# A change to a kernel

A Trainium2 kernel in raw Bass. Each change is traced through the code before it is run; then its result is given, and at the end why.

## The inputs

From the reference program:

~~~python
D_MODEL = 1024
BATCH = 1
SEQ = 512
DEPTH = 1
MEM_LEN = 256
GROUP_WIDTH = D_MODEL // 2
D_MIX = 3 * GROUP_WIDTH
LRU_HEADS = 8
LRU_BLOCK = GROUP_WIDTH // LRU_HEADS
CONV_WIDTH = 4
LRU_C = 8.0
DIFF_HEADS = 4
DIFF_HEAD_DIM = GROUP_WIDTH // DIFF_HEADS
DIFF_QK_DIM = DIFF_HEAD_DIM // 2
MEM_HEADS = 4
MEM_HEAD_DIM = GROUP_WIDTH // MEM_HEADS
Q_BLOCK = 128
N_GROUPS = 4
EXPERTS_PER_GROUP = 8
N_EXPERTS = N_GROUPS * EXPERTS_PER_GROUP
TOP_K = 2
D_EXPERT = 256
EPS = 1e-6
LRU_X_OFF = 0
LRU_G_OFF = LRU_X_OFF + GROUP_WIDTH
DIFF_Q_OFF = LRU_G_OFF + GROUP_WIDTH
DIFF_K_OFF = DIFF_Q_OFF + GROUP_WIDTH
DIFF_V_OFF = DIFF_K_OFF + GROUP_WIDTH
MEM_Q_OFF = DIFF_V_OFF + GROUP_WIDTH
D_IN_PROJ = MEM_Q_OFF + GROUP_WIDTH
kernel_name = 'hymba_rglru_diffattn_hiermoe'
~~~

The reference program's inputs, by name, type and shape:

~~~text
x: float32 [1, 512, 1024]
mem: float32 [1, 256, 1024]
norm1_g: float32 [1, 1024]
w_in: float32 [1, 1024, 3072]
conv_w: float32 [1, 4, 512]
conv_b: float32 [1, 512]
rg_wa: float32 [1, 8, 64, 64]
rg_ba: float32 [1, 512]
rg_wx: float32 [1, 8, 64, 64]
rg_bx: float32 [1, 512]
rg_lambda: float32 [1, 512]
dq_norm_g: float32 [1, 64]
dk_norm_g: float32 [1, 64]
lambda_q1: float32 [1, 64]
lambda_k1: float32 [1, 64]
lambda_q2: float32 [1, 64]
lambda_k2: float32 [1, 64]
diff_head_norm_g: float32 [1, 128]
mem_norm_g: float32 [1024]
w_mem_kv: float32 [1, 1024, 1024]
mq_norm_g: float32 [1, 128]
mk_norm_g: float32 [1, 128]
w_out: float32 [1, 1536, 1024]
norm2_g: float32 [1, 1024]
w_router_group: float32 [1, 1024, 4]
b_router_group: float32 [1, 4]
w_router_expert: float32 [1, 1024, 32]
b_router_expert: float32 [1, 32]
w_expert_gate: float32 [1, 32, 1024, 256]
w_expert_up: float32 [1, 32, 1024, 256]
w_expert_down: float32 [1, 32, 256, 1024]
~~~

## The kernel

This version passes the check below. Parts that the changes do not touch are left out, as marked.

~~~python
from contextlib import ExitStack
import concourse.bass as bass
from concourse import mybir
P = 128
D = 1024
KT = D // P
S = 512
TB = S // P
M = 256
MB = M // P
GW = 512
NF = GW // P
CONV = 4
# ... lines 14 to 16 left out
HD = 128
NG, NE_G = 4, 8
NE = NG * NE_G
FE = 256
EPS = 1e-6
LAM_INIT = 0.2
CAP = 64
ROUNDS = S // CAP
NR = NG + NE
BIG = 2048.0
NEG = -1e30
# ... lines 28 to 34 stand in the diff
ACT = mybir.ActivationFunctionType
AX = mybir.AxisListType.X
INS = ['x', 'mem', 'norm1_g', 'w_in', 'conv_w', 'conv_b', 'rg_wa', 'rg_ba', 'rg_wx', 'rg_bx', 'rg_lambda',
       'dq_norm_g', 'dk_norm_g', 'lambda_q1', 'lambda_k1', 'lambda_q2', 'lambda_k2', 'diff_head_norm_g',
       'mem_norm_g', 'w_mem_kv', 'mq_norm_g', 'mk_norm_g', 'w_out', 'norm2_g',
       'w_router_group', 'b_router_group', 'w_router_expert', 'b_router_expert',
       'w_expert_gate', 'w_expert_up', 'w_expert_down']
def build(nc, a, out):
    tb, mb = range(TB), range(MB)
    mem_units = [(b, hp) for b in tb for hp in range(2)]
    diff_units = [(b, h) for b in tb for h in range(NF)]
    in_order = (2, 3, 4, 5, 0, 1)
    per_head = ('mk', 'mq', 'k', 'q')
    def order_of_work():
# ... lines 49 to 62 left out
        early = [('mk', 0), ('mk', 1), ('mq', 0), ('mq', 1), ('mq', 2), ('mq', 3), ('mv', 0), ('mv', 1)]
# ... lines 64 to 121 left out
    PA = number(tiles)
# ... lines 123 to 148 left out
    PT = number(turns)
# ... lines 150 to 154 left out
    nm = len(mem_units)
    with ExitStack() as ctx:
        def sb(name, shape, dt=F32):
            return ctx.enter_context(nc.sbuf_tensor(name, shape, dt))
        def sem(name):
            return ctx.enter_context(nc.semaphore(name))
        pa = [ctx.enter_context(nc.psum_tensor(f"pa{i}", [P, 512], F32)) for i in range(2)]
        pt = [ctx.enter_context(nc.psum_tensor(f"pt{i}", [P, 512], F32)) for i in range(2)]
        ps = [ctx.enter_context(nc.psum_tensor(f"ps{i}", [P, 512], F32)) for i in range(2)]
        po = [ctx.enter_context(nc.psum_tensor(f"po{i}", [P, 512], F32)) for i in range(2)]
        xn_dram = nc.dram_tensor("xn_scratch", (S, D), F32, kind="Internal").ap()
# ... lines 166 to 182 stand in the diff
        mem_sb = area[:, 3, :].rearrange("p (t d) -> p t d", t=2)
        xs = area[:, 2, :].rearrange("p (t d) -> p t d", t=2)
        k_t, q_t, v_sb = lru[:, 0], lru[:, 1], lru[:, 2]
        e_sb = area[:, 3, :].rearrange("p (u c n) -> p u c n", u=2, c=2)
# ... lines 187 to 199 stand in the diff
        tri = sb("tri", [P, P])
        cmask = sb("cmask", [P, P])
        gates_w = sb("gates_w", [P, 2, NF, P])
        rows = sb("rows", [P, P])
        cols = sb("cols", [P, P])
        gain_in = sb("gain_in", [P, 3, KT])
        lam4 = sb("lam4", [P, 4, QK_DIM])
        lam_s = sb("lam_s", [P, 4])
        wr = sb("wr", [P, KT, NR])
        wr_g = sb("wr_g", [P, KT, NG])
        wr_e = sb("wr_e", [P, KT, NE])
        br = sb("br", [P, NR])
        sp = sb("sp", [P, 10, NF])
# ... lines 213 to 219 left out
        idx_i = sb("idx_i", [P, CAP], I32)
        iota_s = sb("iota_s", [P, CAP])
# ... lines 222 to 225 left out
        def table(*shape):
            n = 1
            for x in shape:
                n *= x
            o = spare[0]
            spare[0] += n
            names = "abcd"[0:len(shape)]
            return memq[:, o:o + n].rearrange(f"p ({' '.join(names)}) -> p {' '.join(names)}",
                                              **{c: x for c, x in zip(names, shape)})
        rt = table(12, TB, 8)
# ... lines 236 to 242 stand in the diff
        idx = sb("idx", [P, UN, 1], U32)
        idy = sb("idy", [P, UN, 1], U32)
# ... lines 245 to 250 stand in the diff
        s_mem = sem("s_mem")
        s_x = [sem(f"s_x{b}") for b in tb]
        s_par = sem("s_par")
        s_g1 = sem("s_g1")
# ... lines 255 to 261 stand in the diff
        pa_done, pt_done, ps_done = sem("pa_done"), sem("pt_done"), sem("ps_done")
        cols_ready = sem("cols_ready")
        in_sum, in_rstd, in_scaled, in_feat = sem("in_sum"), sem("in_rstd"), sem("in_scaled"), sem("in_feat")
        abs_ready, sp_exp, sp_ready, lam_sum, lam_exp, lam_ready = (
            sem(n) for n in ("abs_ready", "sp_exp", "sp_ready", "lam_sum", "lam_exp", "lam_ready"))
        xpad_ready, xc_ready, gelu_ready, sig_ready, a_ready = (
            sem(n) for n in ("xpad_ready", "xc_ready", "gelu_ready", "sig_ready", "a_ready"))
        b2_ready, b_ready, lru_ready = sem("b2_ready"), sem("b_ready"), sem("lru_ready")
        sq_ready, ss_ready, rstd_ready, sc_ready, feat_ready = (
            sem(n) for n in ("sq_ready", "ss_ready", "rstd_ready", "sc_ready", "feat_ready"))
        copied = sem("copied")
        mem_nb, mem_exp, diff_nb, diff_exp, p_ready, pt_ready, pv_done = (
            sem(n) for n in ("mem_nb", "mem_exp", "diff_nb", "diff_exp", "p_ready", "pt_ready", "pv_done"))
        wo_added, x1_stored, sum2, rstd2, scaled2, x2_ready, logits_ready = (
            sem(n) for n in ("wo_added", "x1_stored", "sum2", "rstd2", "scaled2", "x2_ready", "logits_ready"))
        wr_ready, r_exp_in, r_exp_out, sel_ready, cum_read, nr_ready = (
            sem(n) for n in ("wr_ready", "r_exp_in", "r_exp_out", "sel_ready", "cum_read", "nr_ready"))
        xg_loaded = [sem(f"xg_loaded{g}") for g in range(3)]
        res_in = [[sem(f"res_in{b}_{c}") for c in range(2)] for b in tb]
        res_added, out_stored, all_scattered = sem("res_added"), sem("out_stored"), sem("all_scattered")
        carried = [sem("gather_carried"), sem("scatter_carried")]
        xn_stored = [sem(f"xn_stored{b}") for b in tb]
        oh_ready, tab_done, tab_ready = sem("oh_ready"), sem("tab_done"), sem("tab_ready")
# ... lines 285 to 292 stand in the diff
            if k[0] == 'lx':
                return xpad_ready, k[1] + 1
            if k[0] == 'lg':
                return gelu_ready, k[1] + 1
            if k in CP:
# ... lines 298 to 327 left out
        wg_v = a['w_expert_gate'][0].rearrange("e (p k) f -> e p (k f)", k=KT)
        wu_v = a['w_expert_up'][0].rearrange("e (p k) f -> e p (k f)", k=KT)
        wd_v = a['w_expert_down'][0].rearrange("e (p j) n -> e p (j n)", j=2)
# ... lines 331 to 335 left out
        def slot_of(j):
            return (NCH + j) % RING
        def expert_gu(j):
            return ring[:, slot_of(j), 0:2 * KT * FE].rearrange("p (w k f) -> p w k f", w=2, k=KT)
        def expert_d(j):
            return ring[:, slot_of(j), 2 * KT * FE:SLOT].rearrange("p (j n) -> p j n", j=2)
        full = (NE - 3) // UN
        left = NE - full * UN
        def bodies(eng, body):
            for j in range(UN):
                body(j, j, j == 0, False)
            with eng.Fori(1, full) as i:
                e_iter[0] = i
                for j in range(UN):
                    body(i * UN + j, j, False, False)
            for j in range(left):
                body(full * UN + j, j % UN, False, j == left - 1)
        e_iter = [0]
        def all_rounds(eng, round_):
            round_(0)
            eng.wait_ge(nr_ready, 1)
            rounds = eng.value_load(nr_i[0:1, 0:1], min_val=0, max_val=ROUNDS)
# ... lines 358 to 363 stand in the diff
            x_v = a['x'][0].rearrange("(t p) d -> t p d", p=P)
            for b in tb:
                sync.dma_start(x_sb[:, b, :], x_v[b]).then_inc(s_x[b], 16)
                if b == 0:
                    sync.dma_start(gain_in[:, 1, :], a['norm1_g'][0].rearrange("(p k) -> p k", k=KT)).then_inc(s_g1, 16)
            sync.dma_start(chunk('lx'), w_in_v[:, :, 0:512]).then_inc(chunk_in[0], 16)
            o = 0
            for src in (a['conv_w'][0].rearrange("j (f p) -> (j f) p", p=P),
                        a['conv_b'].rearrange("o (f p) -> (o f) p", p=P), a['rg_ba'].rearrange("o (f p) -> (o f) p", p=P),
                        a['rg_bx'].rearrange("o (f p) -> (o f) p", p=P), a['rg_lambda'].rearrange("o (f p) -> (o f) p", p=P)):
                n = src.shape[0]
                sync.dma_start(rows[o:o + n, :], src).then_inc(s_rows, 16)
                o += n
            for c, src in ((C_DQ, a['dq_norm_g']), (C_DK, a['dk_norm_g'])):
                for h in range(2):
                    sync.dma_start(rows[c:c + 1, 64 * h:64 * h + 64], src).then_inc(s_rows, 16)
            for c, src in ((C_DH, a['diff_head_norm_g']), (C_MQ, a['mq_norm_g']), (C_MK, a['mk_norm_g'])):
                sync.dma_start(rows[c:c + 1, :], src).then_inc(s_rows, 16)
            sync.dma_start(mem_sb, a['mem'][0].rearrange("(t p) d -> p t d", p=P)).then_inc(s_mem, 16)
            sync.dma_start(gain_in[:, 0, :], a['mem_norm_g'].rearrange("(p k) -> p k", k=KT)).then_inc(s_par, 16)
            sync.dma_start(gain_in[:, 2, :], a['norm2_g'][0].rearrange("(p k) -> p k", k=KT)).then_inc(s_par, 16)
            sync.dma_start(wr_g[:, :, :], a['w_router_group'][0].rearrange("(p k) g -> p k g", k=KT)).then_inc(s_par, 16)
            sync.dma_start(wr_e[:, :, :], a['w_router_expert'][0].rearrange("(p k) g -> p k g", k=KT)).then_inc(s_par, 16)
            sync.dma_start(br[:, 0:NG], a['b_router_group'].to_broadcast([P, NG])).then_inc(s_par, 16)
            sync.dma_start(br[:, NG:NR], a['b_router_expert'].to_broadcast([P, NE])).then_inc(s_par, 16)
            for n, w in enumerate(('lambda_q1', 'lambda_k1', 'lambda_q2', 'lambda_k2')):
                sync.dma_start(lam4[:, n, :], a[w].to_broadcast([P, QK_DIM])).then_inc(s_par, 16)
            for c, name in enumerate(chunks):
                if c == 0:
                    continue
                if c >= RING:
                    sync.wait_ge(pa_done, chunk_end(c - RING))
                if name in col_of:
                    src = w_in_v[:, :, col_of[name]:col_of[name] + 512]
                elif name in ('mk', 'mv'):
                    o = 0 if name == 'mk' else 512
                    src = w_kv_v[:, :, o:o + 512]
# ... lines 401 to 417 stand in the diff
                for c in range(2):
                    sync.dma_start(res[:, b, c, :], y_v[c, b]).then_inc(res_in[b][c], 16)
            o_v = out[0].rearrange("(t p) d -> t p d", p=P)
            for b in tb:
                sync.wait_ge(res_added, b + 1)
# ... lines 423 to 425 left out
        def _(pool):
            steps = [0]
            def link(ins):
                steps[0] += 1
                ins.then_inc(pool_step, 1)
                pool.wait_ge(pool_step, steps[0])
            link(pool.memset(half_neg[:, :], -0.5))
            link(pool.memset(ident[:, :], 0.0))
            pool.affine_select(out=ident[:, :], in_=ident[:, :], compare_op=ALU.not_equal, fill=1.0,
# ... lines 435 to 473 left out
            for b in tb:
                pool.wait_ge(xn_stored[b], 16)
# ... lines 476 to 478 left out
            def gather(n, j):
# ... lines 480 to 483 left out
                pool.indirect_dma_start(
                    out=xg[0:CAP, g, :], out_offset=None, in_=xn_dram,
                    in_offset=bass.IndirectOffsetOnAxis(ap=idx[0:CAP, j, :], axis=0),
                    bounds_check=S - 1, oob_is_err=False).then_inc(xg_loaded[g], 16)
            def scatter(n, j, u):
                pool.wait_ge(y_copied0, n + 1)
                pool.wait_ge(y_copied1, n + 1)
                carry_waits(n, 1)
                pool.indirect_dma_start(
                    out=y_dram, out_offset=bass.IndirectOffsetOnAxis(ap=idy[0:CAP, j, :], axis=0),
                    in_=y_sb[:, u, :], in_offset=None,
                    bounds_check=2 * S - 1, oob_is_err=False).then_inc(scattered[u], 16)
            def round_(r):
# ... lines 497 to 499 left out
                def expert(e, j, first, last):
                    if not isinstance(e, int) or e + 2 < NE:
                        gather(r * NE + e + 2, (j + 2) % UN)
                    if not first:
                        scatter(r * NE + e - 1, (j - 1) % UN, (j - 1) % 2)
# ... lines 505 to 508 left out
            for u in range(2):
                pool.wait_ge(scattered[u], rounds * (8 * NE))
                pool.tensor_tensor(carrier[0:1, 2 + u:3 + u], half_neg[0:1, 0:1], half_neg[0:1, 0:1], ALU.mult).then_inc(all_scattered, 1)
        @block.scalar
        def _(act_e):
            steps = [0]
            def link(ins):
                steps[0] += 1
                ins.then_inc(act_step, 1)
                act_e.wait_ge(act_step, steps[0])
            def row_squares(n):
                rb = in_order[n]
                if rb >= MB:
                    act_e.wait_ge(s_x[rb - MB], 16)
                    src = x_sb[:, rb - MB, :]
                else:
                    act_e.wait_ge(s_mem, 16)
                    src = mem_sb[:, rb, :]
# ... lines 527 to 535 left out
            def features(k):
# ... lines 537 to 543 left out
                src = pt[PT[k] % 2][:, :].rearrange("p (h t) -> p h t", h=NF)
                sc_ = 1.0 if kind == 'ym' else cols[:, gain_of[kind]:gain_of[kind] + 1]
                act_e.activation(dst[:, :, b * P:(b + 1) * P], src, ACT.Copy, scale=sc_).then_inc(feat_ready, 1)
            def probs(k, n):
                i = PB[k]
                act_e.wait_ge(pt_done, PT[k] + 1)
                if i >= 2:
                    act_e.wait_ge(pv_done, i - 1)
                act_e.activation(p_t[:, i % 2, 0:n], pt[PT[k] % 2][:, 0:n], ACT.Copy).then_inc(pt_ready, 1)
            def tile(k):
                act_e.wait_ge(pa_done, PA[k] + 1)
                src = pa[PA[k] % 2][:, :]
                if k[0] == 'lx':
# ... lines 557 to 559 left out
                    act_e.activation(xpad[:, f % 2, CONV - 1:CONV - 1 + S], src, ACT.Copy).then_inc(xpad_ready, 1)
                elif k[0] == 'lg':
                    act_e.activation(y_t[:, k[1], :], src, ACT.Gelu_apprx_tanh).then_inc(gelu_ready, 1)
                elif k in SM:
                    square(k, src, (pa_done, PA[k] + 1))
                elif k in CP:
                    dst = (mv if k[0] == 'mv' else v_sb)[:, k[1], :]
                    act_e.activation(dst, src, ACT.Copy).then_inc(copied, 1)
            def gate(g, f):
# ... lines 569 to 572 left out
                act_e.activation(dst, ps[n % 2][:, :], ACT.Sigmoid, bias=cols[:, c:c + 1]).then_inc(sig_ready, 1)
            def decay():
                act_e.wait_ge(sp_ready, 1)
                act_e.wait_ge(sig_ready, 2 * NF)
# ... lines 577 to 582 left out
            def mem_exps(u):
                act_e.wait_ge(mem_nb, u + 1)
                if u == 0:
                    act_e.wait_ge(lru_ready, NF)
# ... lines 587 to 592 left out
            def diff_exps(u):
                b, h = diff_units[u]
                n = (b + 1) * P
                for c in range(2):
                    act_e.wait_ge(diff_nb, 2 * u + c + 1)
                    if c == 0:
                        act_e.wait_ge(pt_done, PT[('dt', u - 2) if u >= 2 else ('mt', nm - 2 + u)] + 1)
# ... lines 600 to 603 left out
            def row_squares2(b):
# ... lines 605 to 607 left out
                act_e.activation(cnt[:, 15:16], st_in[:, 0, n:n + 1], ACT.Copy).then_inc(sum2, 1)
            act_e.wait_ge(pads_ready, 1)
            for k in plan:
# ... lines 611 to 635 left out
                if k[0] == 'dt':
                    probs(k, (diff_units[k[1]][0] + 1) * P)
                if k[0] == 'dv':
                    b, h = diff_units[k[1]]
                    if h == NF - 1:
                        square(('yd', b), po[(TB + b) % 2][:, :], (pv_done, nm + k[1] + 1))
                if k[0] == 'xs':
                    row_squares2(k[1])
                if k[0] == 'x2':
                    act_e.wait_ge(scaled2, k[1] + 1)
                    act_e.dma_start(n_v[k[1]], xs2[:, k[1] % 2, :]).then_inc(xn_stored[k[1]], 16)
            act_e.wait_ge(r_exp_in, 1)
# ... lines 648 to 660 stand in the diff
                act_e.wait_ge(y_done, n + 1)
# ... lines 662 to 668 stand in the diff
        def _(pe):
            def bank(banks, uses, freed, k):
                n = uses[k]
                if n >= 2:
                    pe.wait_ge(*freed(n - 2))
                return banks[n % 2]
            def transposes(k, parts, done=pt_done):
                dst = bank(pt, PT, pt_freed, k)
                for src, o in parts:
                    last = pe.transpose(dst[0:src.shape[1], o:o + src.shape[0]], src, ident[0:src.shape[0], 0:src.shape[0]])
                last.then_inc(done, 1)
            def row_turn(n):
                v = xs[:, n % 2, :].rearrange("q (p k) -> q k p", k=KT)
# ... lines 682 to 684 left out
            def tokens(b):
                return slice(M + b * P, M + (b + 1) * P)
            def project(k):
# ... lines 688 to 691 left out
                if name[:2] == 'wo':
                    c, (b, half) = int(name[2]), k[1]
                    y = y_t[:, NF:2 * NF, :] if c == 2 else y_t[:, 0:NF, :]
                    if c == 0:
                        pe.wait_ge(lru_ready, NF)
# ... lines 697 to 706 left out
                for i, (x, y) in enumerate(pairs):
                    last = pe.matmul(dst[:, :], x, y, start=(i == 0), stop=(i == len(pairs) - 1))
                last.then_inc(pa_done, 1)
# ... lines 710 to 717 left out
            def mem_scores(u):
# ... lines 719 to 722 left out
                for i in range(2):
                    last = pe.matmul(dst[:, i * M:(i + 1) * M], mq_t[:, 2 * hp + i, b * P:(b + 1) * P], mk_t[:, 2 * hp + i, :],
                                     start=True, stop=True)
                last.then_inc(ps_done, 1)
            def mem_values(u):
# ... lines 728 to 733 left out
                for i in range(2):
                    h = 2 * hp + i
                    for t in mb:
                        last = pe.matmul(po[b % 2][:, h * HD:(h + 1) * HD], p_t[:, u % 2, (2 * i + t) * P:(2 * i + t + 1) * P],
                                         mv[:, t, h * HD:(h + 1) * HD], start=(t == 0), stop=(t == MB - 1))
                last.then_inc(pv_done, 1)
# ... lines 740 to 748 left out
            def diff_values(u):
# ... lines 750 to 754 left out
                pe.wait_ge(pt_ready, nm + u + 1)
                for t in range(b + 1):
                    last = pe.matmul(po[(TB + b) % 2][:, h * HD:(h + 1) * HD], p_t[:, (nm + u) % 2, t * P:(t + 1) * P],
                                     v_sb[:, t, h * HD:(h + 1) * HD], start=(t == 0), stop=(t == b))
                last.then_inc(pv_done, 1)
# ... lines 760 to 764 left out
            def logits(b):
                pe.wait_ge(x2_ready, 2 * b + 2)
                dst = bank(ps, PS, ps_freed, ('lo', b))
                for i in range(KT):
                    last = pe.matmul(dst[:, 0:NR], x2_t[:, b % 2, i, :], wr[:, i, :], start=(i == 0), stop=(i == KT - 1))
                last.then_inc(ps_done, 1)
            pe.wait_ge(consts, 1)
            for k in plan:
# ... lines 773 to 794 left out
                if k[0] == 'dt':
                    pe.wait_ge(p_ready, k[1] + 1)
                    transposes(k, [(e_sb[:, k[1] % 2, 0, i * P:(i + 1) * P], i * P) for i in range(diff_units[k[1]][0] + 1)])
# ... lines 798 to 806 left out
            for b in tb:
                dst = bank(ps, PS, ps_freed, ('cum', b))
                for c in range(b + 1):
                    last = pe.matmul(dst[:, 0:NE], tri[:, :] if c == b else ones[:, :], sel[:, c, :], start=(c == 0), stop=(c == b))
                last.then_inc(ps_done, 1)
            dst = bank(ps, PS, ps_freed, ('cnt', 0))
# ... lines 813 to 880 stand in the diff
            steps = [0]
            def link(ins):
                steps[0] += 1
                ins.then_inc(dve_step, 1)
                dve.wait_ge(dve_step, steps[0])
            dve.memset(xpad[:, :, 0:CONV], 0.0).then_inc(pads_ready, 1)
            def scale_in(n):
                rb = in_order[n]
                src = x_sb[:, rb - MB, :] if rb >= MB else mem_sb[:, rb, :]
# ... lines 890 to 892 left out
                dve.tensor_scalar(xs[:, n % 2, :], src, st_in[:, 1, n:n + 1], None, ALU.mult).then_inc(in_scaled, 1)
            def gained(dst, k, which, h):
                return dve.tensor_tensor(dst, pt[PT[k] % 2][:, :].rearrange("p (k t) -> p k t", k=4),
                                         gain_in[:, which, 4 * h:4 * h + 4].unsqueeze(2).to_broadcast([P, 4, P]), ALU.mult)
# ... lines 897 to 940 left out
            def convolve(f):
# ... lines 942 to 945 left out
                for j in range(CONV - 1):
                    ins = dve.scalar_tensor_tensor(xc[:, f, :], tap[j], wcol[j], xc[:, f, :], ALU.mult, ALU.add)
                    if j < CONV - 2:
                        link(ins)
                ins.then_inc(xc_ready, 1)
            def inputs():
                dve.wait_ge(xc_ready, NF)
                dve.wait_ge(sig_ready, 2 * NF)
                for f in range(NF):
                    link(dve.tensor_tensor(ix[:, f, :], ix[:, f, :], xc[:, f, :], ALU.mult))
                for f in range(NF):
                    dve.wait_ge(a_ready, f + 1)
                    link(dve.tensor_tensor(xpad[:, f % 2, 0:S], ra[:, f, :], ra[:, f, :], ALU.mult))
                    dve.scalar_tensor_tensor(th[:, f, :], xpad[:, f % 2, 0:S], 1.0, th[:, f, :], ALU.add, ALU.mult).then_inc(b2_ready, 1)
            def recurrence():
                for f in range(NF):
# ... lines 962 to 965 left out
                    dve.tensor_tensor(y_t[:, f, :], xc[:, f, :], y_t[:, f, :], ALU.mult).then_inc(lru_ready, 1)
            def scaled(k, src, scale, g):
# ... lines 968 to 970 left out
                dve.tensor_tensor(sc[:, n % 2, :].rearrange("p (g d) -> p g d", g=g), src[:, :].rearrange("p (g d) -> p g d", g=g),
                                  scale.unsqueeze(2).to_broadcast([P, g, GW // g]), ALU.mult).then_inc(sc_ready, 1)
            def sum_squares(k):
                n, g = SM[k], groups_of[k[0]]
                dve.wait_ge(sq_ready, n + 1)
                dve.tensor_reduce(st[:, 0, n, 0:g], sq[:, n % 2, :].rearrange("p (g d) -> p g d", g=g), AX, ALU.add).then_inc(ss_ready, 1)
# ... lines 977 to 987 left out
            def tile(k):
# ... lines 989 to 992 left out
                elif k in WO:
                    b, half = k[1]
# ... lines 995 to 1029 left out
            def x2_features(b):
                if b >= 2:
                    dve.wait_ge(ps_done, PS[('lo', b - 2)] + 1)
                for h in range(2):
                    k = ('x2', b, h)
                    dve.wait_ge(pt_done, PT[k] + 1)
                    gained(x2_t[:, b % 2, 4 * h:4 * h + 4, :], k, 2, h).then_inc(x2_ready, 1)
            for k in plan:
# ... lines 1038 to 1065 left out
                if k[0] == 'lo':
# ... lines 1067 to 1070 left out
                    dve.tensor_tensor(lg_sb[:, b, :], ps[PS[k] % 2][:, 0:NR], br[:, :], ALU.add).then_inc(logits_ready, 1)
            dve.wait_ge(logits_ready, TB)
# ... lines 1073 to 1080 left out
            dve.tensor_tensor(rt[:, 1, :, 0:NG], lg_sb[:, :, 0:NG], bc(rt[:, 2, :, 0], NG), ALU.subtract).then_inc(r_exp_in, 1)
# ... lines 1082 to 1090 left out
            dve.tensor_tensor(rt[:, 5, :, 0], rt[:, 7, :, 1], rt[:, 7, :, 0], ALU.subtract).then_inc(r_exp_in, 1)
# ... lines 1092 to 1105 left out
            for b in tb:
# ... lines 1107 to 1111 left out
                ins = dve.tensor_tensor(sel[:, b, :].rearrange("p (g e) -> p g e", g=NG), gsel,
# ... lines 1113 to 1115 left out
            ins.then_inc(sel_ready, 1)
            dve.wait_ge(sel_ready, 1)
            link(dve.tensor_copy(tab_r[:, :, :, 0], bc(tok[:, :], NE)))
            link(dve.tensor_copy(tab_r[:, :, :, 1], comb[:, :, :]))
            link(dve.tensor_tensor(tab_r[:, :, :, 2], tab_r[:, :, :, 2], bc(tok[:, :], NE), ALU.add))
            for b in tb:
                n = PS[('cum', b)]
                dve.wait_ge(ps_done, n + 1)
                dve.scalar_tensor_tensor(posm[:, b, :], ps[n % 2][:, 0:NE], 1.0, sel[:, b, :], ALU.add, ALU.mult).then_inc(cum_read, 1)
            dve.wait_ge(cum_read, TB)
            link(dve.tensor_scalar(posm[:, :, :], posm[:, :, :], -1.0, None, ALU.add))
            n = PS[('cnt', 0)]
            dve.wait_ge(ps_done, n + 1)
            link(dve.tensor_reduce(cnt[:, 0:1], ps[n % 2][:, 0:NE], AX, ALU.max))
            link(dve.tensor_scalar(cnt[:, 1:9], iota_s[:, 0:8], float(CAP), cnt[:, 0:1], ALU.mult, ALU.is_lt))
            link(dve.tensor_reduce(cnt[:, 9:10], cnt[:, 1:9], AX, ALU.add))
            dve.tensor_copy(nr_i[:, :], cnt[:, 9:10]).then_inc(nr_ready, 1)
# ... lines 1133 to 1139 stand in the diff
            def x_features(n, u):
# ... lines 1141 to 1188 stand in the diff
            for b in tb:
                for c in range(2):
                    dve.wait_ge(res_in[b][c], 16)
                    ins = dve.tensor_tensor(x_sb[:, b, :], x_sb[:, b, :], res[:, b, c, :], ALU.add)
                    if c == 0:
                        link(ins)
                ins.then_inc(res_added, 1)
# ... lines 1196 to 1210 left out
~~~

## The check

Each version is built for the chip and then run in the instruction-level simulator with its race detector on. The run must end, and the outputs must be finite and agree with the reference within bounds. A version can fail by a data race, a semaphore race, a deadlock, NaN or inf, wrong values, a read of memory that it has not written, or a refusal by the build. The simulator fills memory that was never written with NaN and refuses most reads of bytes that still belong to an earlier tile.

## Change 1, to the kernel above

~~~diff
--- before.py
+++ after.py
@@ -28,7 +28,10 @@
 RING = 3
 SLOT = KT * 2 * FE + 2 * D
 UN = 2 * RING
+PIECES = 3
+TABS = 4
 F32 = mybir.dt.float32
+F32R = mybir.dt.float32r
 I32 = mybir.dt.int32
 U32 = mybir.dt.uint32
 ALU = mybir.AluOpType
@@ -166,17 +169,10 @@
         y_dram = nc.dram_tensor("y_scratch", (2 * S, D), F32, kind="Internal").ap()
         ring = sb("ring", [P, RING, SLOT])
         x_sb = sb("x_sb", [P, TB, D])
-        act_t = sb("act_t", [P, KT * (M + S)])
-        act = act_t[:, :].rearrange("p (k n) -> p k n", k=KT)
-        sq = sb("sq", [P, 2, GW])
-        sc = sb("sc", [P, 2, GW])
-        y_t = sb("y_t", [P, 2 * NF, S])
-        p_t = sb("p_t", [P, 2, S])
         memq = sb("memq", [P, 4096])
         mk_t = memq[:, 0:1024].rearrange("p (h m) -> p h m", h=NF)
         mv = memq[:, 1024:2048].rearrange("p (t v) -> p t v", t=MB)
         mq_t = memq[:, 2048:4096].rearrange("p (h s) -> p h s", h=NF)
-        xpad = sb("xpad", [P, 2, S + CONV])
         area = sb("area", [P, 4, NF * S])
         lru = area[:, :, :].rearrange("p w (f s) -> p w f s", f=NF)
         xc, ra, ix, th = lru[:, 0], lru[:, 1], lru[:, 2], lru[:, 3]
@@ -187,13 +183,12 @@
         flat = area[:, :, :].rearrange("p w n -> p (w n)")
         xg = flat[:, 0:3 * D].rearrange("p (u d) -> p u d", u=3)
         xg_t = flat[:, 3072:4096].rearrange("p (u k s) -> p u k s", u=2, k=KT)
-        silu = flat[0:CAP, 4096:4608].rearrange("p (u f) -> p u f", u=2)
-        h_sb = flat[:, 4608:5120].rearrange("p (u f) -> p u f", u=2)
-        h_t = flat[:, 5120:5376].rearrange("p (u j s) -> p u j s", u=2, j=2)
-        y_sb = flat[0:CAP, 5376:7424].rearrange("p (u d) -> p u d", u=2)
-        xs2 = act_t[:, 0:2048].rearrange("p (u d) -> p u d", u=2)
-        x2_t = act_t[:, 2048:4096].rearrange("p (u k n) -> p u k n", u=2, k=KT)
-        squares = act_t[:, 4096:6144].rearrange("p (u d) -> p u d", u=2)
+        silu = flat[0:CAP, 4096:4352]
+        h_sb = flat[:, 4352:4864].rearrange("p (u f) -> p u f", u=2)
+        h_t = flat[:, 4864:5120].rearrange("p (u j s) -> p u j s", u=2, j=2)
+        y_sb = flat[0:CAP, 5120:7168].rearrange("p (u d) -> p u d", u=2)
+        gu_sum = flat[0:CAP, 7168:7680]
+        gu_low = flat[0:CAP, 7680:8192]
         res = ring[:, 0:2, :].rearrange("p r n -> p (r n)")[:, 0:TB * 2 * D].rearrange("p (b c d) -> p b c d", b=TB, c=2)
         ident = sb("ident", [P, P])
         ones = sb("ones", [P, P])
@@ -236,7 +231,7 @@
         rprod = table(TB, NE)
         sel, comb, posm = table(TB, NE), table(TB, NE), table(TB, NE)
         tab_r = table(TB, NE, 3)
-        onehot = table(2, TB, CAP)
+        onehot = table(2, TABS, TB * CAP)
         rti = sb("rti", [P, 2, TB, 8], U32)
         tab = sb("tab", [P, NE, 3])
         carrier = sb("carrier", [1, 4])
@@ -245,6 +240,22 @@
         gw = sb("gw", [P, UN, 1])
         nr_i = sb("nr_i", [P, 1], I32)
         cnt = sb("cnt", [P, 16])
+        with ExitStack() as early:
+            def sb_early(name, shape):
+                return early.enter_context(nc.sbuf_tensor(name, shape, F32))
+            act_t = sb_early("act_t", [P, KT * (M + S)])
+            y_t = sb_early("y_t", [P, 2 * NF, S])
+            sq = sb_early("sq", [P, 2, GW])
+            sc = sb_early("sc", [P, 2, GW])
+            p_t = sb_early("p_t", [P, 2, S])
+            xpad = sb_early("xpad", [P, 2, S + CONV])
+        act = act_t[:, :].rearrange("p (k n) -> p k n", k=KT)
+        xs2 = act_t[:, 0:2048].rearrange("p (u d) -> p u d", u=2)
+        x2_t = act_t[:, 2048:4096].rearrange("p (u k n) -> p u k n", u=2, k=KT)
+        squares = act_t[:, 4096:6144].rearrange("p (u d) -> p u d", u=2)
+        w_hi = sb("w_hi", [P, PIECES, 2, KT // 2, FE], F32R)
+        w_lo = sb("w_lo", [P, PIECES, 2, KT // 2, FE], F32R)
+        x_hl = sb("x_hl", [P, 2, KT, 2 * CAP], F32R)
         C_CONV, C_CB, C_BA, C_BX, C_LAM, C_DQ, C_DK, C_DH, C_MQ, C_MK, N_ROWS = 0, 16, 20, 24, 28, 32, 33, 34, 35, 36, 37
         gain_of = {'q': C_DQ, 'k': C_DK, 'yd': C_DH, 'mq': C_MQ, 'mk': C_MK}
         groups_of = {'q': 8, 'k': 8, 'yd': 4, 'mq': 4, 'mk': 4, 'ym': 4}
@@ -255,7 +266,11 @@
         s_rows = sem("s_rows")
         s_gw = sem("s_gw")
         chunk_in = [sem(f"chunk_in{c}") for c in range(NCH)]
-        expert_in = [sem(f"expert_in{j}") for j in range(UN)]
+        gate_up_in = [sem(f"gate_up_in{j}") for j in range(UN)]
+        down_in = [sem(f"down_in{j}") for j in range(UN)]
+        hi_ready, lo_ready, piece_used = sem("hi_ready"), sem("lo_ready"), sem("piece_used")
+        x_hi_ready, x_lo_ready, low_ready, sum_ready = (
+            sem(n) for n in ("x_hi_ready", "x_lo_ready", "low_ready", "sum_ready"))
         consts, more_consts = sem("consts"), sem("more_consts")
         pool_step, act_step, dve_step = sem("pool_step"), sem("act_step"), sem("dve_step")
         pads_ready = sem("pads_ready")
@@ -285,8 +300,8 @@
         idx_ready, xt_done, xt_ready = (
             sem(n) for n in ("idx_ready", "xt_done", "xt_ready"))
         scattered = [sem("scattered0"), sem("scattered1")]
-        gu_done, silu_ready, h_ready, ht_done, ht_ready, y_done, y_copied0, y_copied1, round_done = (
-            sem(n) for n in ("gu_done", "silu_ready", "h_ready", "ht_done", "ht_ready", "y_done", "y_copied0",
+        silu_ready, h_ready, ht_done, ht_ready, y_done, y_copied0, y_copied1, round_done = (
+            sem(n) for n in ("silu_ready", "h_ready", "ht_done", "ht_ready", "y_done", "y_copied0",
                              "y_copied1", "round_done"))
         def pa_freed(n):
             k = tiles[n]
@@ -358,6 +373,25 @@
             with eng.Fori(1, ROUNDS) as r:
                 with eng.If(r < rounds):
                     round_(r)
+        def arrived(r, e, j, d, buffers, per_expert):
+            b = (j + d) % buffers
+            per_round = per_expert * len([x for x in range(NE) if x % buffers == b])
+            if isinstance(e, int):
+                return r * per_round + per_expert * ((e + d) // buffers + 1)
+            return r * per_round + (e_iter[0] * (UN // buffers * per_expert) + per_expert * ((j + d) // buffers + 1))
+        def exists(e, d):
+            return not isinstance(e, int) or e + d < NE
+        def gate_up_raw(j, half):
+            k = KT // 2
+            return expert_gu(j)[:, :, half * k:(half + 1) * k, :]
+        def split(eng, r, e, j, d, half, write):
+            if not exists(e, d):
+                return
+            if half == 0:
+                eng.wait_ge(gate_up_in[(j + d) % UN], arrived(r, e, j, d, UN, 32))
+            if not isinstance(e, int) or 2 * (e + d) + half >= PIECES:
+                eng.wait_ge(piece_used, 2 * (r * NE + e) + (2 * d + half - PIECES + 1))
+            write((2 * (j + d) + half) % PIECES, gate_up_raw((j + d) % UN, half))
         block = ctx.enter_context(nc.Block())
         @block.sync
         def _(sync):
@@ -401,17 +435,34 @@
                 else:
                     src = w_out_v[int(name[2])]
                 sync.dma_start(chunk(name), src).then_inc(chunk_in[c], 16)
-            def load(n, e, j):
-                if isinstance(n, int) and n < RING:
+            def row_of(v, e):
+                return v[e] if isinstance(e, int) else v[bass.ds(e, 1)].rearrange("o p n -> (o p) n")
+            w = KT * FE
+            def load_gate_up(r, e, j, d):
+                if not exists(e, d):
+                    return
+                n = e + d
+                if isinstance(r, int) and isinstance(n, int) and n < RING:
                     sync.wait_ge(pa_done, chunk_end(NCH - RING + n))
-                else:
-                    sync.wait_ge(y_done, n - RING + 1)
-                w = KT * FE
-                slot = ring[:, slot_of(j), :]
-                for m, src in enumerate((wg_v, wu_v, wd_v)):
-                    row = src[e] if isinstance(e, int) else src[bass.ds(e, 1)].rearrange("o p n -> (o p) n")
-                    sync.dma_start(slot[:, m * w:(m + 1) * w], row).then_inc(expert_in[j], 16)
-            all_rounds(sync, lambda r: bodies(sync, lambda e, j, first, last: load(r * NE + e, e, j)))
+                elif not isinstance(n, int) or n >= RING:
+                    sync.wait_ge(hi_ready, r * (2 * NE) + n * 2 - (2 * RING - 2))
+                    sync.wait_ge(lo_ready, r * (2 * NE) + n * 2 - (2 * RING - 2))
+                slot = ring[:, slot_of((j + d) % UN), :]
+                for m, v in enumerate((wg_v, wu_v)):
+                    sync.dma_start(slot[:, m * w:(m + 1) * w], row_of(v, n)).then_inc(gate_up_in[(j + d) % UN], 16)
+            def load_down(r, e, j):
+                if not isinstance(e, int) or e >= RING:
+                    sync.wait_ge(y_done, r * NE + e - (RING - 1))
+                sync.dma_start(ring[:, slot_of(j), 2 * w:3 * w], row_of(wd_v, e)).then_inc(down_in[j], 16)
+            def weights(r):
+                if not isinstance(r, int):
+                    sync.wait_ge(y_done, r * NE)
+                load_gate_up(r, 0, 0, 0)
+                def expert(e, j, first, last):
+                    load_gate_up(r, e, j, 1)
+                    load_down(r, e, j)
+                bodies(sync, expert)
+            all_rounds(sync, weights)
             sync.wait_ge(all_scattered, 2)
             y_v = y_dram.rearrange("(c t p) d -> c t p d", c=2, p=P)
             for b in tb:
@@ -648,13 +699,14 @@
             act_e.activation(rt[:, 1, :, 0:NG], rt[:, 1, :, 0:NG], ACT.Exp).then_inc(r_exp_out, 1)
             act_e.wait_ge(r_exp_in, 2)
             act_e.activation(rt[:, 5, :, 0:1], rt[:, 5, :, 0:1], ACT.Exp).then_inc(r_exp_out, 1)
-            def expert(r, e, j, first, last):
-                n = r * NE + e
-                u = j % 2
-                act_e.wait_ge(gu_done, n + 1)
-                act_e.activation(silu[:, u, :], pa[u][0:CAP, 0:FE], ACT.Silu).then_inc(silu_ready, 1)
-                if not first:
-                    y_half(n - 1, (j - 1) % 2)
+            act_e.wait_ge(logits_ready, TB)
+            act_e.wait_ge(pv_done, nm + len(diff_units))
+            def high_bits(i, raw):
+                act_e.activation(w_hi[:, i, :, :, :], raw, ACT.Copy).then_inc(hi_ready, 1)
+            def x_high(n, u):
+                act_e.wait_ge(xt_ready, n + 1)
+                act_e.activation(x_hl[:, u, :, 0:CAP], xg_t[:, u, :, :], ACT.Copy).then_inc(x_hi_ready, 1)
+            def h_features(n, u):
                 act_e.wait_ge(ht_done, n + 1)
                 act_e.activation(h_t[:, u, :, :], ps[0][:, 0:2 * CAP].rearrange("p (j s) -> p j s", j=2), ACT.Copy).then_inc(ht_ready, 1)
             def y_half(n, u):
@@ -662,7 +714,27 @@
                 act_e.wait_ge(scattered[u], n * 8 - 8 * u)
                 act_e.activation(y_sb[:, u, 0:512], po[0][0:CAP, :], ACT.Copy).then_inc(y_copied0, 1)
             def round_(r):
-                bodies(act_e, lambda e, j, first, last: expert(r, e, j, first, last))
+                if not isinstance(r, int):
+                    act_e.wait_ge(piece_used, r * (2 * NE))
+                for p in range(PIECES):
+                    split(act_e, r, 0, 0, p // 2, p % 2, high_bits)
+                x_high(r * NE, 0)
+                def expert(e, j, first, last):
+                    n, u = r * NE + e, j % 2
+                    split(act_e, r, e, j, 1, 1, high_bits)
+                    if not first:
+                        h_features(n - 1, 1 - u)
+                    act_e.wait_ge(piece_used, n * 2 + 2)
+                    act_e.activation(gu_low, pa[u][CAP:2 * CAP, :], ACT.Copy).then_inc(low_ready, 1)
+                    if not last:
+                        x_high(n + 1, 1 - u)
+                    act_e.wait_ge(sum_ready, n + 1)
+                    act_e.activation(silu, gu_sum[:, 0:FE], ACT.Silu).then_inc(silu_ready, 1)
+                    split(act_e, r, e, j, 2, 0, high_bits)
+                    if not first:
+                        y_half(n - 1, 1 - u)
+                bodies(act_e, expert)
+                h_features(r * NE + NE - 1, (NE - 1) % 2)
                 y_half(r * NE + NE - 1, (NE - 1) % 2)
             all_rounds(act_e, round_)
         @block.tensor
@@ -813,68 +885,71 @@
             for c in tb:
                 last = pe.matmul(dst[:, 0:NE], ones[:, :], sel[:, c, :], start=(c == 0), stop=(c == TB - 1))
             last.then_inc(ps_done, 1)
-            def x_turn(r, e, j):
-                n, g = r * NE + e, j % 3
-                pe.wait_ge(xg_loaded[g], gathered(r, e, j))
+            def x_turn(r, e, j, d):
+                n, g = r * NE + e + d, (j + d) % 3
+                pe.wait_ge(xg_loaded[g], arrived(r, e, j, d, 3, 16))
                 pe.wait_ge(xt_ready, n)
                 v = xg[:, g, :].rearrange("q (p k) -> q k p", k=KT)
                 pe.transpose(pt[0][:, 0:P], v[:, 0, :], ident[:, :])
                 for i in range(1, KT):
                     last = pe.transpose(pt[0][:, i * CAP:(i + 1) * CAP], v[0:CAP, i, :], ident[0:CAP, 0:CAP])
                 last.then_inc(xt_done, 1)
-            def down(n, j, u):
+            def h_turn(n, u):
+                pe.wait_ge(h_ready, n + 1)
+                pe.wait_ge(ht_ready, n)
+                v = h_sb[:, u, :].rearrange("q (p j) -> q j p", j=2)
+                pe.transpose(ps[0][:, 0:P], v[:, 0, :], ident[:, :])
+                pe.transpose(ps[0][:, CAP:P], v[0:CAP, 1, :], ident[0:CAP, 0:CAP]).then_inc(ht_done, 1)
+            def down(r, e, j, d):
+                n, j_, u = r * NE + e + d, (j + d) % UN, (j + d) % 2
                 pe.wait_ge(ht_ready, n + 1)
                 pe.wait_ge(y_copied0, n)
                 pe.wait_ge(y_copied1, n)
-                w = expert_d(j)
+                pe.wait_ge(down_in[j_], arrived(r, e, j, d, UN, 16))
+                w = expert_d(j_)
                 for half in range(2):
                     for i in range(2):
                         last = pe.matmul(po[half][0:CAP, :], h_t[:, u, i, :], w[:, i, half * 512:(half + 1) * 512],
                                          start=(i == 0), stop=(i == 1))
                 last.then_inc(y_done, 1)
             def round_(r):
-                for e in range(NE):
-                    t = r * NE + e
-                    pe.wait_ge(oh_ready, t + 1)
-                    pe.wait_ge(tab_ready, t)
-                    for b in tb:
-                        last = pe.matmul(ps[1][0:CAP, 0:3], onehot[:, e % 2, b, :], tab_r[:, b, e, :], start=(b == 0), stop=(b == TB - 1))
+                for g in range(NE // TABS):
+                    pe.wait_ge(oh_ready, r * (NE // TABS) + g + 1)
+                    if not isinstance(r, int) or g >= 2:
+                        pe.wait_ge(tab_ready, r * (NE // TABS) + g - 1)
+                    for q in range(TABS):
+                        o = 16 * (g % 2) + 3 * q
+                        for b in tb:
+                            last = pe.matmul(ps[1][0:CAP, o:o + 3], onehot[:, g % 2, q, b * CAP:(b + 1) * CAP],
+                                             tab_r[:, b, g * TABS + q, :], start=(b == 0), stop=(b == TB - 1))
                     last.then_inc(tab_done, 1)
-                x_turn(r, 0, 0)
+                x_turn(r, 0, 0, 0)
                 def expert(e, j, first, last_):
-                    n = r * NE + e
-                    u = j % 2
-                    pe.wait_ge(xt_ready, n + 1)
-                    pe.wait_ge(expert_in[j], load_count(r, e, j))
+                    n, u = r * NE + e, j % 2
+                    pe.wait_ge(x_hi_ready, n + 1)
+                    pe.wait_ge(x_lo_ready, n + 1)
                     if not (isinstance(n, int) and n < 2):
-                        pe.wait_ge(h_ready, n - 1)
-                    w = expert_gu(j)
-                    for i in range(KT):
-                        last = pe.matmul(pa[u][0:CAP, :].rearrange("p (w f) -> p w f", w=2), xg_t[:, u, i, :], w[:, :, i, :],
-                                         start=(i == 0), stop=(i == KT - 1))
-                    last.then_inc(gu_done, 1)
+                        pe.wait_ge(sum_ready, n - 1)
+                    out_ = pa[u][:, :].rearrange("p (w f) -> p w f", w=2)
+                    for half in range(2):
+                        pe.wait_ge(hi_ready, n * 2 + half + 1)
+                        pe.wait_ge(lo_ready, n * 2 + half + 1)
+                        piece = (2 * j + half) % PIECES
+                        for i in range(KT // 2):
+                            k = half * (KT // 2) + i
+                            for w in (w_hi, w_lo):
+                                last = pe.matmul(out_, x_hl[:, u, k, :], w[:, piece, :, i, :],
+                                                 start=(k == 0 and w is w_hi), stop=(k == KT - 1 and w is w_lo))
+                        last.then_inc(piece_used, 1)
+                    if not first:
+                        h_turn(n - 1, 1 - u)
                     if not last_:
-                        x_turn(r, e + 1, (j + 1) % UN)
+                        x_turn(r, e, j, 1)
                     if not first:
-                        down(n - 1, (j - 1) % UN, (j - 1) % 2)
-                    pe.wait_ge(h_ready, n + 1)
-                    pe.wait_ge(ht_ready, n)
-                    v = h_sb[:, u, :].rearrange("q (p j) -> q j p", j=2)
-                    pe.transpose(ps[0][:, 0:P], v[:, 0, :], ident[:, :])
-                    pe.transpose(ps[0][:, CAP:P], v[0:CAP, 1, :], ident[0:CAP, 0:CAP]).then_inc(ht_done, 1)
+                        down(r, e, j, -1)
                 bodies(pe, expert)
-                down(r * NE + NE - 1, (NE - 1) % UN, (NE - 1) % 2)
-            def gathered(r, e, j):
-                per = 16 * len([x for x in range(NE) if x % 3 == j % 3])
-                if isinstance(e, int):
-                    return r * per + 16 * (e // 3 + 1)
-                return r * per + (e_iter[0] * (UN // 3 * 16) + 16 * ((j if j else UN) // 3 + 1))
-            def load_count(r, e, j):
-                per = [len([x for x in range(NE) if x % UN == jj]) for jj in range(UN)]
-                if isinstance(e, int):
-                    k = e // UN
-                    return r * (48 * per[j]) + 48 * (k + 1)
-                return r * (48 * per[j]) + (e_iter[0] + 1) * 48
+                h_turn(r * NE + NE - 1, (NE - 1) % 2)
+                down(r, NE - 1, (NE - 1) % UN, 0)
             all_rounds(pe, round_)
         @block.vector
         def _(dve):
@@ -1133,7 +1208,13 @@
             dve.wait_ge(pa_done, PA[('v', TB - 1)] + 1)
             link(dve.memset(h_sb, 0.0))
             dve.memset(xg, 0.0).then_inc(xt_done, 3)
-            def indices(n, e, j):
+            def low_bits(i, raw):
+                dve.tensor_tensor(w_lo[:, i, :, :, :], raw, w_hi[:, i, :, :, :], ALU.subtract).then_inc(lo_ready, 1)
+            def split_low(r, e, j, d, half):
+                if exists(e, d):
+                    dve.wait_ge(hi_ready, 2 * (r * NE + e) + (2 * d + half + 1))
+                split(dve, r, e, j, d, half, low_bits)
+            def indices(e, j):
                 dve.tensor_scalar(idx[0:CAP, j, :], tab[0:CAP, e, 0:1], BIG, None, ALU.add)
                 dve.tensor_scalar(idy[0:CAP, j, :], tab[0:CAP, e, 2:3], BIG, None, ALU.add)
                 dve.tensor_copy(gw[0:CAP, j, :], tab[0:CAP, e, 1:2]).then_inc(idx_ready, 1)
@@ -1141,48 +1222,65 @@
                 dve.wait_ge(xt_done, n + 4)
                 dve.tensor_tensor(xg_t[:, u, :, :], pt[0][:, :].rearrange("p (k s) -> p k s", k=KT),
                                   gain_in[:, 2, :].unsqueeze(2).to_broadcast([P, KT, CAP]), ALU.mult).then_inc(xt_ready, 1)
+            def x_low(n, u):
+                dve.wait_ge(x_hi_ready, n + 1)
+                dve.tensor_tensor(x_hl[:, u, :, CAP:2 * CAP], xg_t[:, u, :, :], x_hl[:, u, :, 0:CAP], ALU.subtract).then_inc(x_lo_ready, 1)
             def y_half(n, u):
                 dve.wait_ge(y_done, n + 1)
                 dve.wait_ge(scattered[u], n * 8 - 8 * u)
                 dve.tensor_copy(y_sb[:, u, 512:1024], po[1][0:CAP, :]).then_inc(y_copied1, 1)
             def round_(r):
+                groups = NE // TABS
                 if not isinstance(r, int):
-                    dve.wait_ge(tab_done, r * NE)
+                    dve.wait_ge(tab_done, r * groups)
+                    for u in range(2):
+                        dve.wait_ge(scattered[u], r * (8 * NE))
                     dve.tensor_scalar(posm[:, :, :], posm[:, :, :], -float(CAP), None, ALU.add).then_inc(round_done, 1)
                     dve.wait_ge(round_done, r)
-                for e in range(NE + 1):
-                    if e < NE:
-                        t = r * NE + e
-                        if e >= 2:
-                            dve.wait_ge(tab_done, t - 1)
-                        dve.tensor_tensor(onehot[:, e % 2, :, :], iota_s[:, :].unsqueeze(1).to_broadcast([P, TB, CAP]),
-                                          posm[:, :, e].unsqueeze(2).to_broadcast([P, TB, CAP]), ALU.is_equal).then_inc(oh_ready, 1)
-                    if e >= 1:
-                        t = r * NE + e - 1
-                        dve.wait_ge(tab_done, t + 1)
-                        dve.tensor_copy(tab[0:CAP, e - 1, :], ps[1][0:CAP, 0:3]).then_inc(tab_ready, 1)
-                dve.wait_ge(tab_ready, r * NE + NE)
-                if not isinstance(r, int):
-                    for u in range(2):
-                        dve.wait_ge(scattered[u], r * (8 * NE))
-                for e in range(3):
-                    indices(r * NE + e, e, e)
+                for g in range(groups + 1):
+                    if g < groups:
+                        if g >= 2:
+                            dve.wait_ge(tab_done, r * groups + g - 1)
+                        for q in range(TABS):
+                            e = g * TABS + q
+                            ins = dve.tensor_tensor(onehot[:, g % 2, q, :].rearrange("p (b s) -> p b s", b=TB),
+                                                    iota_s[:, :].unsqueeze(1).to_broadcast([P, TB, CAP]),
+                                                    posm[:, :, e].unsqueeze(2).to_broadcast([P, TB, CAP]), ALU.is_equal)
+                        ins.then_inc(oh_ready, 1)
+                    if g >= 1:
+                        o, e = 16 * ((g - 1) % 2), (g - 1) * TABS
+                        dve.wait_ge(tab_done, r * groups + g)
+                        dve.tensor_copy(tab[0:CAP, e:e + TABS, :],
+                                        ps[1][0:CAP, o:o + 3 * TABS].rearrange("p (e c) -> p e c", c=3)).then_inc(tab_ready, 1)
+                    if g == 1:
+                        dve.wait_ge(tab_ready, r * groups + 1)
+                        for e in range(3):
+                            indices(e, e)
+                dve.wait_ge(tab_ready, r * groups + groups)
+                for p in range(PIECES):
+                    split_low(r, 0, 0, p // 2, p % 2)
                 x_features(r * NE, 0)
+                x_low(r * NE, 0)
                 def expert(e, j, first, last):
-                    n = r * NE + e
-                    u = j % 2
+                    n, u = r * NE + e, j % 2
+                    split_low(r, e, j, 1, 1)
                     if not last:
-                        x_features(n + 1, (j + 1) % 2)
+                        x_features(n + 1, 1 - u)
+                    dve.wait_ge(low_ready, n + 1)
+                    dve.tensor_tensor(gu_sum, pa[u][0:CAP, :], gu_low, ALU.add).then_inc(sum_ready, 1)
+                    if not last:
+                        x_low(n + 1, 1 - u)
                     dve.wait_ge(silu_ready, n + 1)
-                    dve.scalar_tensor_tensor(h_sb[0:CAP, u, :], silu[:, u, :], gw[0:CAP, j, :], pa[u][0:CAP, FE:2 * FE],
+                    dve.scalar_tensor_tensor(h_sb[0:CAP, u, :], silu, gw[0:CAP, j, :], gu_sum[:, FE:2 * FE],
                                              ALU.mult, ALU.mult).then_inc(h_ready, 1)
+                    split_low(r, e, j, 2, 0)
                     if not first:
-                        y_half(n - 1, (j - 1) % 2)
-                    if isinstance(e, int) and e + 3 >= NE:
+                        y_half(n - 1, 1 - u)
+                    if not exists(e, 3):
                         return
                     if not isinstance(e, int) or e + 3 >= UN:
                         dve.wait_ge(scattered[1 - u], n * 8 - 8 - 8 * (1 - u))
-                    indices(n + 3, e + 3, (j + 3) % UN)
+                    indices(e + 3, (j + 3) % UN)
                 bodies(dve, expert)
                 y_half(r * NE + NE - 1, (NE - 1) % 2)
             all_rounds(dve, round_)
~~~

### Trace

1. Hunks in diff order.
 - Constants: `PIECES = 3`, `TABS = 4`, `F32R`.
 - `act_t`, `sq`, `sc`, `y_t`, `p_t`, `xpad` leave the main stack and go into an inner `early` stack that closes. `w_hi`, `w_lo`, `x_hl` are allocated after it.
 - `flat` is recut: `silu`, `h_sb`, `h_t`, `y_sb`, and new `gu_sum`, `gu_low`.
 - `onehot` grows to `(2, TABS, TB*CAP)`.
 - Semaphores: `expert_in` becomes `gate_up_in` and `down_in`. New are `hi_ready`, `lo_ready`, `piece_used`, `x_hi_ready`, `x_lo_ready`, `low_ready`, `sum_ready`; `gu_done` goes.
 - Helpers `arrived`, `exists`, `split`.
 - Sync: gate/up and down loads are separated.
 - ACT: writes `w_hi`, `x_hl` high halves, `gu_low`.
 - PE: tables in groups of four on `ps[1]`; F32R matmuls into all of `pa[u]`.
 - DVE: writes `w_lo`, `x_hl` low halves, `gu_sum`; `indices` move into the table loop.

2. Space. The early tensors hold 6144 + 4096 + 1024 + 1024 + 1024 + 1032 = 14344 floats. The new ones hold 3·2·4·256 = 6144, twice, and 2·8·128 = 2048: 14336. They fit in the same bytes, so SBUF does not grow there. `flat` ends at 7680 + 512 = 8192, exactly the area. The tables sum to 384 + 128 + 384 + 384 + 2048 = 3328 of 4096; the start value of `spare` is left out.

3. Piece counts. Piece p = 2(e+d)+half sits in buffer p mod 3, and UN·2 = 12 is a multiple of 3, so the mapping holds in the loop. The wait is `2*(r*NE+e) + (2d+half-2)`. For e=0, d=1, half=1 that is 1, so piece 0 is used before piece 3 overwrites it. For e=6, d=2, half=0 (piece 16) it is 14, so pieces 0 to 13 are used, and piece 13 shares buffer 1. At a round change 64 mod 3 is 1, but `act_e.wait_ge(piece_used, r * (2 * NE))` empties all buffers, and DVE follows through `hi_ready`. Correct.

4. Loads. Expert n≥3 waits for 2n−4 on both ready counts: n=3 waits 2, both halves of expert 0. `load_down` waits for e−2 on `y_done`: e=3 waits 1. `arrived` for e=6i+j gives 32·(i+(j+d)//6+1). With i=1, j=5, d=1 (expert 12, third use of index 0) it gives 96. Fori e runs 6 to 23, so e+2 ≤ 25 exists. These agree.

5. Deadlock? In expert n, ACT's `split(...,1,1)` needs piece 2n used. PE needs `x_hi_ready` n+1 (given in ACT expert n−1), `x_lo_ready`, and `sum_ready` n−1. `h_features(n-1)` needs `h_turn(n-1)`, which follows PE's two halves, whose pieces were made an expert earlier. DVE gives `h_ready` n in its expert n−1. `x_turn(n+1)` follows `h_turn`, and DVE's `x_features(n+1)` follows that. No cycle appears.

6. Single buffers. `gu_low` for n is written after ACT waited `sum_ready` for n−1. `gu_sum` is read by DVE only after `silu_ready`, which follows `sum_ready`, so its read-after-write is fenced. `pa[u]` is read by ACT first, then by DVE behind `low_ready`, and PE rewrites it behind `sum_ready` n−1. No two engines meet on that bank.

7. Operands. PE sees F32R on both sides, a 128-column stationary and 512 moving columns, one bank. Rows 0–63 hold x_hi·w and rows 64–127 x_lo·w, and their sum is the product. ACT reads partitions 64–127 and writes 0–63, each operand with its own start. `start` is true only for k=0 with `w_hi`. The arithmetic is right.

8. Who last used the bytes under the new tensors? If the allocator is a stack, `w_hi` covers `act_t` exactly, `w_lo` covers `y_t`, `sq`, `sc`, and `x_hl` covers `p_t` and 1024 floats of `xpad`. `x2_t` (floats 2048–4095) is read by the logits matmuls; `act_e.wait_ge(logits_ready, TB)` covers it. `p_t` is covered by the `pv_done` wait. `y_t` is read by the output projections, which precede the logits on PE. `sq` and `sc` have readers and writers before the logits too.

9. There is also `xs2`, floats 0–2047, which is piece 0 of `w_hi` (2·4·256 = 2048 floats). Besides the PE transposes it has another reader: `act_e.dma_start(n_v[k[1]], xs2[:, k[1] % 2, :]).then_inc(xn_stored[k[1]], 16)`. Blocks 2 and 3 are the last readers of halves 0 and 1. Does ACT wait for them before `high_bits(0, ...)`? Its printed waits are `r_exp_in` 2, `logits_ready` 4, `pv_done` and `gate_up_in[0]` 32. The logits path goes xs2 → PE → DVE and never through the store. The gate/up load waits `pa_done` alone. The printed waiter on `xn_stored` is Pool, before its gathers, and those reach ACT only through `x_high`, after the three pieces. That ACT issued the DMA itself helps nothing: the Trainium skill's DMA page makes the completion semaphore the ordering a kernel author has. So the write of `w_hi[:, 0]` is not ordered after the DMA's read of `xs2`. The left-out DVE lines could contain a wait on the last two stores, but no printed line shows one. Before the change nothing in the expert phase reused `act_t`.

10. Table loop. At g the columns are o = 16·(g%2) in `ps[1]`. PE at g=1 waits only for `oh_ready` 2; at g=2 for `tab_ready` 1. DVE at g=1 first issues `onehot` for group 1 with `ins.then_inc(oh_ready, 1)`, then waits `tab_done` 1 and copies `ps[1][0:CAP, 0:12]`. PE may therefore write columns 16–27 while DVE reads columns 0–11. Does the column split help? The Trainium skill's PSUM page states that two engines on one bank and quadrant collide at disjoint columns too. The old code waited `tab_ready` t before each group, so it serialised these. At g=2 the same holds: `tab_ready` 1 covers copy 0, while copy 1 can run beside group 2. The bytes themselves are safe, since copy g−2 precedes group g, but the bank access is unordered.

11. The remaining moved reads. `indices(0..2)` stand behind `tab_ready` r·8+1, which covers experts 0–3. The `scattered` wait now precedes them, so `idx` and `idy` are free in later rounds. `onehot[g%2]` is rewritten behind `tab_done` g−1. These close.

12. Weighing. Two accesses are unordered: the ACT write to `w_hi` piece 0 over `xs2` while its store to DRAM may be reading, and PE and DVE on bank `ps[1]` during the tables. Both are data races, one by bytes and one by bank; neither needs wrong values to be reported. Counts, shapes and arithmetic hold up otherwise. What could save the version is a hidden wait on the last `xn_stored`, together with a detector that looks at PSUM by bytes only. The forecast is a data race.

Verdict before the run: it fails with a data race (chance of passing: 21 in 100).

### Result

The version failed with a data race.

~~~text
RaceCondition: Single-core race (core 0)
WRITE(w_hi) without proper synchronization with prior op READ(act_t) that updates xn_stored2 to 16, but this WRITE only waited on xn_stored2 >= 0. The prior op is SDMA packets on HWDGE queue of Activation (qActDynamicHW) engines 0,1,2,3,4,5,6,7,8,9,10,11,12,13,14,15 (#2 on engine 0).
Prior Instruction I-1897 : ACT DMACopy wait:S[scaled2]>=3 out=[dt.float32@xn_scratch_set+262144:[[1024, 128], [1, 1024]]] in=[dt.float32@act_t_set:[[6144, 128], [1, 1024]]] queue=qActDynamicHW mode=Copy oob_is_err=True cce_op=AluOpType.bypass single_packet=False ant_dge_precooked=True  update:S[xn_stored2]+=16
Current Instruction I-1921 : ACT Activation wait:S[gate_up_in0]>=32 out=[dt.float32r@w_hi_set:[[6144, 128], [1, 2048]]] in=[dt.float32@ring_set+12288:[[18432, 128], [2048, 2], [1, 1024]], 0, 1, 0] func=ActivationFunctionType.Copy  update:S[hi_ready]++1
~~~

## Trying a fix

Step 9 found it: I-1921 writes `w_hi` floats 0 to 2047 while I-1897, counted by `xn_stored2`, may still read `act_t` floats 0 to 1023. `xn_stored[3]` needs the same wait. Step 10's bank `ps[1]` fault is mended too, by waiting for `tab_ready`.

~~~diff
--- before.py
+++ after.py
@@ -702,4 +702,6 @@
             act_e.wait_ge(logits_ready, TB)
             act_e.wait_ge(pv_done, nm + len(diff_units))
+            for b in tb:
+                act_e.wait_ge(xn_stored[b], 16)
             def high_bits(i, raw):
                 act_e.activation(w_hi[:, i, :, :, :], raw, ACT.Copy).then_inc(hi_ready, 1)
@@ -916,6 +918,5 @@
                 for g in range(NE // TABS):
                     pe.wait_ge(oh_ready, r * (NE // TABS) + g + 1)
-                    if not isinstance(r, int) or g >= 2:
-                        pe.wait_ge(tab_ready, r * (NE // TABS) + g - 1)
+                    pe.wait_ge(tab_ready, r * (NE // TABS) + g)
                     for q in range(TABS):
                         o = 16 * (g % 2) + 3 * q
~~~

Every store from `xs2` completes before ACT writes any piece, and `w_lo` follows through `hi_ready`. The four stores depend on no expert work, so the waits cannot form a cycle. In the tables, group g waits for g copies, whose `onehot` was issued earlier, so that handshake also ends. The remaining risk is another overlap under `y_t`, `p_t` or `xpad`, or a count in the long loop, hidden by the first message. A pass is likelier than not. Chance of passing: 76 in 100.

The patched version passed the check.

The run confirms that the added waits remove the reported race and end without deadlock; the patched version was not run on a chip. It cures the fault. The `tab_ready` hunk was not tested alone, so its bank fault is unproven by a run; it gives up the overlap of group g with copy g−1. The store waits could also stand before the first `load_gate_up`, whose count ACT awaits.

## Why change 1 failed

The deciding rule is from the Trainium skill's DMA page: a DMA's completion semaphore is the ordering available, and having issued the DMA from ACT orders nothing after its data. Before the change `act_t` had its own bytes, so no printed expert write touched `xs2`. A chip can be harmed too: a late store would carry weight bits into `xn_scratch`, though how often is not run.

The trace in hindsight. The forecast was right, by step 9, which names the reported pair. One small slip, step 5: "whose pieces were made an expert earlier". Piece 2n+1 is made in expert n−1, but piece 2n in expert n−2 (the first three before the loop); no cycle follows.

The result settles step 8's "If the allocator is a stack" for `w_hi` over `act_t`, and step 9's doubt about a hidden wait: none ordered the pair. Step 8's remarks on `y_t`, `sq` and `sc` rested partly on left-out lines.

Step 10's second fault, PE and DVE meeting on `ps[1]` at disjoint columns, is not in the message. The PSUM page makes it real on the chip. The patched version does not have it: group g waits for g copies of its round, so no copy is left to run beside it.

To carry over. When a freed buffer's bytes are given to new tensors, list every last reader and writer of the old one, DMAs included, and require the new writer to be ordered after each of them; for a DMA and a compute writer that means after the DMA's completion semaphore has its full count, even when the same engine issued it.
